# MoE expert loop: order of the overflow-slot preparation for the next expert around the rare full-overflow block, and the count registers of that block

A Trainium2 kernel in Tile, reviewed for correctness before it was run.

## The reference

~~~python
import math
import jax, jax.numpy as jnp
from jax import lax
import numpy as np
D_MODEL = 1024
BATCH = 1
SEQ = 256
DEPTH = 1
CHUNK = 64
A_HEADS = 8
A_LATENT = 128
IDX_HEADS = 8
IDX_DIM = 64
TOPK_KEYS_MAX = 256
A_QBLOCK = 64
REL_BUCKETS = 32
REL_MAX_DIST = 128
SSM_D_INNER = 1024
SSM_HEADDIM = 64
SSM_HEADS = SSM_D_INNER // SSM_HEADDIM
SSM_GROUPS = 4
SSM_STATE = 128
SSM_CONV = 4
SSM_CONV_DIM = SSM_D_INNER + 2 * SSM_GROUPS * SSM_STATE
DT_MIN = 0.001
DT_MAX = 0.1
N_EXPERTS = 32
TOPK_EXPERTS = 4
D_FF_EXPERT = D_MODEL
SWIGLU_LIMIT = 7.0
SWIGLU_ALPHA = 1.702
MOE_BLOCK = 256
DEEPNORM_ALPHA = (2.0 * DEPTH) ** 0.25
DEEPNORM_BETA = (8.0 * DEPTH) ** -0.25
LN_EPS = 1e-5
IN_SPLITS = (A_HEADS * A_LATENT, A_LATENT, IDX_HEADS * IDX_DIM, IDX_DIM, IDX_HEADS,
             SSM_D_INNER, SSM_CONV_DIM, SSM_HEADS, D_MODEL, D_MODEL)
D_IN_PROJ = sum(IN_SPLITS)
kernel_name = "hybrid_dsa_ssd_moe_streaming_block"
def layer_norm(x, eps=LN_EPS):
    x32 = x.astype(jnp.float32)
    mu = jnp.mean(x32, -1, keepdims=True)
    var = jnp.mean(jnp.square(x32 - mu), -1, keepdims=True)
    return ((x32 - mu) * lax.rsqrt(var + eps)).astype(x.dtype)
def rms_norm(x, w, eps=LN_EPS):
    x32 = x.astype(jnp.float32)
    y = x32 * lax.rsqrt(jnp.mean(jnp.square(x32), -1, keepdims=True) + eps)
    return y.astype(x.dtype) * w
def t5_bucket(rel):
    half = REL_BUCKETS // 2
    max_exact = half // 2
    ret = (rel > 0).astype(jnp.int32) * half
    n = jnp.abs(rel)
    nf = jnp.maximum(n, 1).astype(jnp.float32)
    large = max_exact + (jnp.log(nf / max_exact) / math.log(REL_MAX_DIST / max_exact)
                         * (half - max_exact)).astype(jnp.int32)
    large = jnp.minimum(large, half - 1)
    return ret + jnp.where(n < max_exact, n, large)
def sparse_indexed_attention(q, kv, iq, ik, iw, rel_bias):
    bsz, seq = kv.shape[0], kv.shape[1]
    n_sel = min(TOPK_KEYS_MAX, seq // 4)
    n_blk = seq // A_QBLOCK
    key_chunk = jnp.arange(seq, dtype=jnp.int32) // CHUNK
    q_pos = jnp.arange(seq, dtype=jnp.int32).reshape(n_blk, A_QBLOCK)
    def blocks(a):
        return jnp.swapaxes(a.reshape(bsz, n_blk, A_QBLOCK, *a.shape[2:]), 0, 1)
    gather_keys = jax.vmap(lambda a, i: a[i])
    def one_block(args):
        qb, iqb, iwb, pos = args
        q_chunk = pos // CHUNK
        idx = jnp.einsum('bqhd,bsd->bqhs', iqb, ik) * IDX_DIM ** -0.5
        score = jnp.einsum('bqhs,bqh->bqs', jax.nn.relu(idx), iwb).astype(jnp.float32)
        admissible = key_chunk[None, :] <= q_chunk[:, None]
        score = jnp.where(admissible[None], score, -jnp.inf)
        _, sel = lax.top_k(score, n_sel)
        kv_sel = gather_keys(kv, sel)
        logits = jnp.einsum('bqhc,bqkc->bqhk', qb, kv_sel).astype(jnp.float32) * A_LATENT ** -0.5
        bias = rel_bias[t5_bucket(sel - pos[None, :, None])].astype(jnp.float32)
        logits = logits + jnp.transpose(bias, (0, 1, 3, 2))
        valid = (sel // CHUNK) <= q_chunk[None, :, None]
        logits = jnp.where(valid[:, :, None, :], logits, -jnp.inf)
        probs = jax.nn.softmax(logits, axis=-1).astype(kv.dtype)
        return jnp.einsum('bqhk,bqkc->bqhc', probs, kv_sel)
    out = lax.map(one_block, (blocks(q), blocks(iq), blocks(iw), q_pos))
    return jnp.swapaxes(out, 0, 1).reshape(bsz, seq, A_HEADS * A_LATENT)
def segsum(a):
    t = a.shape[-1]
    cs = jnp.cumsum(a, axis=-1)
    d = cs[..., :, None] - cs[..., None, :]
    return jnp.where(jnp.tril(jnp.ones((t, t), dtype=bool)), d, -jnp.inf)
def ssd_mixer(z, xbc, dt_raw, conv_w, conv_b, dt_bias, a_log, d_skip, norm_w):
    bsz, seq = xbc.shape[0], xbc.shape[1]
    n_ch = seq // CHUNK
    hpg = SSM_HEADS // SSM_GROUPS
    xbc = lax.conv_general_dilated(xbc, conv_w[:, None, :], window_strides=(1,),
                                   padding=((SSM_CONV - 1, 0),),
                                   dimension_numbers=('NWC', 'WIO', 'NWC'),
                                   feature_group_count=SSM_CONV_DIM) + conv_b
    xbc = jax.nn.silu(xbc)
    xs, bm, cm = jnp.split(xbc, [SSM_D_INNER, SSM_D_INNER + SSM_GROUPS * SSM_STATE], axis=-1)
    xs = xs.reshape(bsz, n_ch, CHUNK, SSM_GROUPS, hpg, SSM_HEADDIM)
    bm = bm.reshape(bsz, n_ch, CHUNK, SSM_GROUPS, SSM_STATE)
    cm = cm.reshape(bsz, n_ch, CHUNK, SSM_GROUPS, SSM_STATE)
    dt = jax.nn.softplus((dt_raw + dt_bias).astype(jnp.float32))
    a = -jnp.exp(a_log.astype(jnp.float32))
    dt = dt.reshape(bsz, n_ch, CHUNK, SSM_GROUPS, hpg)
    a_dt = jnp.transpose(dt * a.reshape(SSM_GROUPS, hpg), (0, 3, 4, 1, 2))
    xdt = xs * dt[..., None]
    a_cs = jnp.cumsum(a_dt, axis=-1)
    lmat = jnp.exp(segsum(a_dt))
    cb = jnp.einsum('bclgn,bcsgn->bcgls', cm, bm)
    y_diag = jnp.einsum('bcgls,bgrcls,bcsgrp->bclgrp', cb, lmat, xdt)
    decay_states = jnp.exp(a_cs[..., -1:] - a_cs)
    states = jnp.einsum('bclgn,bgrcl,bclgrp->bcgrpn', bm, decay_states, xdt)
    chunk_decay = jnp.exp(a_cs[..., -1])
    def step(h, inp):
        st, dec = inp
        return h * dec[..., None, None] + st, h
    h0 = jnp.zeros((bsz, SSM_GROUPS, hpg, SSM_HEADDIM, SSM_STATE), states.dtype)
    _, prev = lax.scan(step, h0, (jnp.swapaxes(states, 0, 1), jnp.moveaxis(chunk_decay, -1, 0)))
    prev = jnp.swapaxes(prev, 0, 1)
    y_off = jnp.einsum('bclgn,bcgrpn,bgrcl->bclgrp', cm, prev, jnp.exp(a_cs))
    y = y_diag + y_off + xs * d_skip.reshape(SSM_GROUPS, hpg)[:, :, None]
    y = y.reshape(bsz, seq, SSM_D_INNER) * jax.nn.silu(z)
    yg = y.reshape(bsz, seq, SSM_GROUPS, SSM_D_INNER // SSM_GROUPS).astype(jnp.float32)
    yg = yg * lax.rsqrt(jnp.mean(jnp.square(yg), -1, keepdims=True) + LN_EPS)
    return yg.reshape(bsz, seq, SSM_D_INNER).astype(z.dtype) * norm_w
def moe_ffn(u, w_router, b_router, w1, b1, w2, b2):
    bsz, seq, d = u.shape
    n_tok = bsz * seq
    n_asg = n_tok * TOPK_EXPERTS
    xt = u.reshape(n_tok, d)
    logits = (xt @ w_router + b_router).astype(jnp.float32)
    top_val, top_idx = lax.top_k(logits, TOPK_EXPERTS)
    gates = jax.nn.softmax(top_val, axis=-1).astype(u.dtype)
    e_flat = top_idx.reshape(n_asg)
    tok_flat = jnp.arange(n_asg, dtype=jnp.int32) // TOPK_EXPERTS
    g_flat = gates.reshape(n_asg)
    order = jnp.argsort(e_flat)
    e_sorted = e_flat[order]
    counts = jax.ops.segment_sum(jnp.ones((n_asg,), jnp.int32), e_flat, num_segments=N_EXPERTS)
    starts = jnp.cumsum(counts) - counts
    padded = (counts + MOE_BLOCK - 1) // MOE_BLOCK * MOE_BLOCK
    pends = jnp.cumsum(padded)
    pstarts = pends - padded
    dest = pstarts[e_sorted] + jnp.arange(n_asg, dtype=jnp.int32) - starts[e_sorted]
    n_blocks = n_asg // MOE_BLOCK + N_EXPERTS
    n_slots = n_blocks * MOE_BLOCK
    slot_tok = jnp.zeros((n_slots,), jnp.int32).at[dest].set(tok_flat[order])
    slot_gate = jnp.zeros((n_slots,), u.dtype).at[dest].set(g_flat[order])
    block_start = jnp.arange(n_blocks, dtype=jnp.int32) * MOE_BLOCK
    block_expert = jnp.minimum(jnp.sum(block_start[:, None] >= pends[None, :], axis=1), N_EXPERTS - 1)
    def expert_block(acc, inp):
        tok, g, e = inp
        h = xt[tok] @ w1[e] + b1[e]
        gate, up = h[:, :D_FF_EXPERT], h[:, D_FF_EXPERT:]
        gate = jnp.minimum(gate, SWIGLU_LIMIT)
        up = jnp.clip(up, -SWIGLU_LIMIT, SWIGLU_LIMIT)
        act = (up + 1.0) * gate * jax.nn.sigmoid(SWIGLU_ALPHA * gate)
        y = act @ w2[e] + b2[e]
        return acc.at[tok].add(y * g[:, None]), None
    acc, _ = lax.scan(expert_block, jnp.zeros((n_tok, d), xt.dtype),
                      (slot_tok.reshape(n_blocks, MOE_BLOCK), slot_gate.reshape(n_blocks, MOE_BLOCK),
                       block_expert))
    return acc.reshape(bsz, seq, d)
def setup_inputs(seed: int = 0) -> dict:
    key = jax.random.key(seed)
    ks = jax.random.split(key, 28)
    def nrm(k, shape, scale):
        return jax.random.normal(k, shape, jnp.float32) * scale
    u_dt = jax.random.uniform(ks[11], (DEPTH, SSM_HEADS), jnp.float32)
    dt0 = jnp.exp(u_dt * (math.log(DT_MAX) - math.log(DT_MIN)) + math.log(DT_MIN))
    return {
        'x': nrm(ks[0], (BATCH, SEQ, D_MODEL), 1.0),
        'c': nrm(ks[1], (BATCH, D_MODEL), 1.0),
        'w_mod': nrm(ks[2], (DEPTH, D_MODEL, 6 * D_MODEL), 0.5 * D_MODEL ** -0.5),
        'b_mod': nrm(ks[3], (DEPTH, 6 * D_MODEL), 0.02),
        'w_in': nrm(ks[4], (DEPTH, D_MODEL, D_IN_PROJ), D_MODEL ** -0.5),
        'kv_norm_w': 1.0 + nrm(ks[5], (DEPTH, A_LATENT), 0.1),
        'idx_k_norm_w': 1.0 + nrm(ks[6], (DEPTH, IDX_DIM), 0.1),
        'idx_k_norm_b': nrm(ks[7], (DEPTH, IDX_DIM), 0.02),
        'rel_bias': nrm(ks[8], (REL_BUCKETS, A_HEADS), 0.5),
        'conv_w': nrm(ks[9], (DEPTH, SSM_CONV, SSM_CONV_DIM), SSM_CONV ** -0.5),
        'conv_b': nrm(ks[10], (DEPTH, SSM_CONV_DIM), 0.02),
        'dt_bias': dt0 + jnp.log(-jnp.expm1(-dt0)),
        'a_log': jnp.log(jax.random.uniform(ks[12], (DEPTH, SSM_HEADS), jnp.float32, 1.0, 16.0)),
        'd_skip': 1.0 + nrm(ks[13], (DEPTH, SSM_HEADS), 0.1),
        'ssm_norm_w': 1.0 + nrm(ks[14], (DEPTH, SSM_D_INNER), 0.1),
        'w_proj_a': nrm(ks[15], (DEPTH, A_HEADS * A_LATENT, D_MODEL), (A_HEADS * A_LATENT) ** -0.5),
        'w_proj_b': nrm(ks[16], (DEPTH, SSM_D_INNER, D_MODEL), SSM_D_INNER ** -0.5),
        'w_out': nrm(ks[17], (DEPTH, D_MODEL, D_MODEL), DEEPNORM_BETA * D_MODEL ** -0.5),
        'ln1_g': 1.0 + nrm(ks[18], (DEPTH, D_MODEL), 0.1),
        'ln1_b': nrm(ks[19], (DEPTH, D_MODEL), 0.02),
        'w_router': nrm(ks[20], (DEPTH, D_MODEL, N_EXPERTS), D_MODEL ** -0.5),
        'b_router': nrm(ks[21], (DEPTH, N_EXPERTS), 0.01),
        'w1': nrm(ks[22], (DEPTH, N_EXPERTS, D_MODEL, 2 * D_FF_EXPERT), D_MODEL ** -0.5),
        'b1': nrm(ks[23], (DEPTH, N_EXPERTS, 2 * D_FF_EXPERT), 0.02),
        'w2': nrm(ks[24], (DEPTH, N_EXPERTS, D_FF_EXPERT, D_MODEL), DEEPNORM_BETA * D_FF_EXPERT ** -0.5),
        'b2': nrm(ks[25], (DEPTH, N_EXPERTS, D_MODEL), 0.02),
        'ln2_g': 1.0 + nrm(ks[26], (DEPTH, D_MODEL), 0.1),
        'ln2_b': nrm(ks[27], (DEPTH, D_MODEL), 0.02),
    }
def reference(x, c, w_mod, b_mod, w_in, kv_norm_w, idx_k_norm_w, idx_k_norm_b, rel_bias,
              conv_w, conv_b, dt_bias, a_log, d_skip, ssm_norm_w, w_proj_a, w_proj_b, w_out,
              ln1_g, ln1_b, w_router, b_router, w1, b1, w2, b2, ln2_g, ln2_b):
    bsz, seq, _ = x.shape
    split_at = np.cumsum(IN_SPLITS)[:-1].tolist()
    for l in range(DEPTH):
        mod = jax.nn.silu(c) @ w_mod[l] + b_mod[l]
        shift1, scale1, gate1, shift2, scale2, gate2 = [m[:, None, :] for m in jnp.split(mod, 6, axis=-1)]
        u = layer_norm(x) * (1.0 + scale1) + shift1
        proj = u @ w_in[l]
        q_a, kv_a, iq, ik, iw, z, xbc, dt_raw, g_a, g_b = jnp.split(proj, split_at, axis=-1)
        q_a = q_a.reshape(bsz, seq, A_HEADS, A_LATENT)
        kv_a = rms_norm(kv_a, kv_norm_w[l])
        iq = iq.reshape(bsz, seq, IDX_HEADS, IDX_DIM)
        ik = layer_norm(ik) * idx_k_norm_w[l] + idx_k_norm_b[l]
        iw = iw * IDX_HEADS ** -0.5
        o_a = sparse_indexed_attention(q_a, kv_a, iq, ik, iw, rel_bias)
        o_b = ssd_mixer(z, xbc, dt_raw, conv_w[l], conv_b[l], dt_bias[l], a_log[l],
                        d_skip[l], ssm_norm_w[l])
        merged = jax.nn.sigmoid(g_a) * (o_a @ w_proj_a[l]) + jax.nn.sigmoid(g_b) * (o_b @ w_proj_b[l])
        x = layer_norm(DEEPNORM_ALPHA * x + gate1 * (merged @ w_out[l])) * ln1_g[l] + ln1_b[l]
        u2 = layer_norm(x) * (1.0 + scale2) + shift2
        y = moe_ffn(u2, w_router[l], b_router[l], w1[l], b1[l], w2[l], b2[l])
        x = layer_norm(DEEPNORM_ALPHA * x + gate2 * y) * ln2_g[l] + ln2_b[l]
    return x
_drawn_inputs = setup_inputs
def setup_inputs(seed=0):
    import zlib
    import numpy as np
    out = dict(_drawn_inputs(seed))
    spreads = {}
    factors = {'b_mod': 4.306,
     'kv_norm_w': 8.0,
     'idx_k_norm_w': 8.0,
     'idx_k_norm_b': 8.0,
     'rel_bias': 7.255,
     'conv_b': 8.0,
     'd_skip': 8.0,
     'ssm_norm_w': 6.309,
     'ln1_b': 2.698,
     'b_router': 38.697,
     'b1': 26.738,
     'b2': 8.0,
     'ln2_b': 3.132}
    for name, (base, spread) in spreads.items():
        noise = np.random.default_rng([zlib.crc32(name.encode()), seed]).standard_normal(out[name].shape)
        drawn = base * np.exp(spread * noise) if base else spread * noise
        out[name] = __import__('jax').numpy.asarray(drawn.astype(out[name].dtype))
    for name, factor in factors.items():
        out[name] = (out[name] * factor).astype(out[name].dtype)
    return out
~~~

## The kernel before

This version deadlocked:

~~~text
DeadlockException: Deadlock detected!
Tile sT2_4781 (needed by I-4741, BassTileConditionalBlock from kernel.py::1476) is waiting for a slot of tag 'sT2' (without tag= or offset=, a tile's tag is its name) of pool 'moe' (bufs=1); all of that tag's slots are held by sT2_4679.
If the tiles on a line above must be live at the same time, raise bufs= for their tag or give some of them another tag.
  line 1538, in kernel: arrays = build(nc, inputs)
  line 1531, in build: with tile.TileContext(nc) as tc:
~~~

Parts that the change does not touch are left out, as marked.

~~~python
import math
from contextlib import ExitStack
import numpy as np
import concourse.bass as bass
import concourse.tile as tile
from concourse import mybir
from concourse._compat import with_exitstack
F32 = mybir.dt.float32
F32R = mybir.dt.float32r
BF = mybir.dt.bfloat16
I32 = mybir.dt.int32
AF = mybir.ActivationFunctionType
OP = mybir.AluOpType
AX = mybir.AxisListType
PSUM = bass.MemoryType.PSUM
P = 128
D = 1024
S = 256
KD = 8
NH = 8
NE = 32
EPS = 1e-5
SWIGLU_LIMIT = 7.0
SWIGLU_ALPHA = 1.702
ALPHA = 2.0 ** 0.25
BIG = 1e30
GONE = -3e38
C_Q, C_KV, C_IQ, C_IK, C_Z, C_XBC, C_DT, C_GA, C_GB = 0, 1024, 1152, 1664, 1736, 2760, 4808, 4824, 5848
UNIT = 2048
RING_A = 4
RING_B = 9
RING_C = 4
EARLY = 4
# ... lines 34 to 39 left out
DQ = 2
UG = (1, 3, 5)
SPL = 0
HW = {1: 2, 2: 2, 3: 2, 4: 6}
WARM = [0, 4, 16, 8, 1]
NA = 512
NB = 768
MARK = 0
MSB = (1, 3, 5, 6, 7)
MSZ = (0, 1, 2)
MSF = (1, 2, 3, 4, 5)
MSG = (0, 1, 2)
W512 = 5
M = 64
FULL = 3 * M
LATE = 2
def shape_constants():
# ... lines 57 to 62 left out
    iota = np.tile(np.concatenate([p % 32 + 1, p % 64 + 1]).astype(f32)[None, :], (P, 1))
# ... lines 64 to 80 left out
def kernel_body(ctx, tc, A, out, dbg=None):
# ... lines 82 to 85 left out
    V = nc.vector
    G = nc.gpsimd
    def dump(name, ap):
        if dbg is not None and (dbg is True or name in dbg):
            t = nc.dram_tensor("dbg_" + name, ap.shape, ap.dtype, kind="ExternalOutput").ap()
# ... lines 91 to 93 left out
    const = ctx.enter_context(tc.tile_pool(name="const", bufs=1))
    ring_a = ctx.enter_context(tc.tile_pool(name="ring_a", bufs=1))
    ring_b = ctx.enter_context(tc.tile_pool(name="ring_b", bufs=1))
    dram = ctx.enter_context(tc.tile_pool(name="dram", bufs=1, space=bass.MemoryType.DRAM))
    mstack = ExitStack()
    mgp = mstack.enter_context(tc.tile_pool(name="mgp", bufs=1, side="right"))
    fstack = ExitStack()
    fp = fstack.enter_context(tc.tile_pool(name="front", bufs=1))
    ps = fstack.enter_context(tc.tile_pool(name="fps", bufs=1, space=PSUM))
    def ring_tile():
        return ring_a.tile([P, UNIT], F32, name="wa", bufs=RING_A)
# ... lines 105 to 116 left out
    cst = const.tile([P, 544], F32, name="cst")
# ... lines 118 to 123 left out
    x_t = const.tile([P, 2, D], F32, name="x_t")
    n2 = const.tile([P, 2, D], F32, name="n2")
    modT = const.tile([P, 48], F32, name="modT")
    b1s = const.tile([96, 2048], BF, name="b1s")
    mod_d = dram.tile([3, 4, 512], F32, name="mod_d")
    epst = const.tile([P, 1], F32, name="epst")
    V.memset(epst, EPS)
    identb = const.tile([P, P], BF, name="identb")
    V.tensor_copy(identb, ident)
    zb = const.tile([P, P], BF, name="zb")
    G.memset(zb, 0.0)
    onesb = const.tile([P, P], BF, name="onesb")
# ... lines 136 to 138 left out
    def ln_stats(pool, src, n):
        nch = (n + 511) // 512
        st = pool.tile([P, nch, 6], F32, name="ln_st", bufs=2)
        for i in range(nch):
            V.bn_stats(out=st[:, i, :], in_=src[:, i * 512:min(n, (i + 1) * 512)])
        mv = pool.tile([P, 4], F32, name="ln_mv", bufs=4)
# ... lines 145 to 148 left out
    def b8f(nm, dt=F32):
        return ring_b.tile([P, UNIT], dt, name=nm, tag="wb", bufs=RING_B)
    def b8(nm, dt=F32):
        return b8f(nm, dt).rearrange("p (k s) -> p k s", k=KD)
    def w512(nm):
        return fp.tile([P, 512], F32, name=nm, tag="w512", bufs=W512)
    def w256(nm):
        return fp.tile([P, S], F32, name=nm, tag="w256", bufs=4)
    def pj():
        return ps.tile([P, 512], F32, name="pj", bufs=3)
    def pm():
        return ps.tile([P, 512], F32, name="pm", bufs=3)
    def ptr():
        return ps.tile([P, 512], F32, name="ptr", bufs=2)
    ones = fp.tile([P, P], F32, name="ones")
# ... lines 164 to 166 left out
    prmT = fp.tile([P, 104], F32, name="prmT")
    cT = fp.tile([P, KD], F32, name="cT")
# ... lines 169 to 172 left out
    def mod_bias(part):
        bm = fp.tile([P, 512], F32, name="bm")
        for j in range(4):
            o = part * 2048 + j * 512
            nc.scalar.dma_start(bm[32 * j:32 * j + 32, :], bcast_rows(b_mod[o:o + 512], 32))
        bms.append(bm)
    mps = {}
    def mod_load(part, k, tile_fn=ring_tile):
        return load_rows(w_mod[k * P:(k + 1) * P, part * 2048:(part + 1) * 2048], tile_fn)
    macc = {}
    def mod_step_v(part, k):
        w = mod_load(part, k)[:, 0, :]
        if k == 0:
            macc[part] = mgp.tile([P, UNIT], F32, name="macc%d" % part, tag="mgT%d" % part)
# ... lines 187 to 197 left out
    def mod_step(part, k, w=None):
        if k == 0:
            mps[part] = pm()
        w = mod_load(part, k) if w is None else w
        for j in range(4):
            mm(mps[part][32 * j:32 * j + 32, :], lhsT=cT[:, k:k + 1].to_broadcast([P, 32]),
# ... lines 204 to 245 left out
    def after(ins, blk):
        tc.add_manual_dep(ins.ins, blk, mybir.DependencyInfo(mybir.DependencyClass.NoSync, mybir.DependencyReason.DATA),
# ... lines 248 to 259 left out
    def w_parts():
        return [mgp.tile([P, KD * P], F32R, name=nm, bufs=3) for nm in ("wh", "wl")]
    def half_split(w, eng=None):
        wh, wl = (v.rearrange("p (k m) -> p k m", k=4) for v in w_parts())
        spl_n[0] += 1
        split(w, wh, wl, eng or (G if spl_n[0] % 2 == 0 else V))
        return wh, wl
    def half_prod(t, h, parts, ns=(0, 1, 2)):
# ... lines 268 to 280 left out
    for q in range(4):
        mwa.append(mod_half_load(0, q))
        if q < 2:
            nc.sync.dma_start(x_t[:, q, :], A["x"][0, q * P:(q + 1) * P, :])
# ... lines 285 to 323 left out
    dtb = fp.tile([P, 2], F32, name="dtb")
    relb = fp.tile([32, NH], F32, name="relb")
    t5 = b8f("t5")[0:32, 0:384]
    cst2 = fp.tile([P, 512], F32, name="cst2")
    cst3 = b8f("cst3")[:, 0:384]
    kvw = fp.tile([P, P], F32, name="kvw")
    ikw = fp.tile([P, 2, 64], F32, name="ikw")
    dskip = fp.tile([P, 8], F32, name="dskip")
# ... lines 332 to 357 left out
    def prod(o, src, xh, xl, m=P, parts=None):
        wh, wl = parts or split_w(src, m)
        for k in range(KD):
            for i, (a, b) in enumerate(((wh, xh), (wh, xl), (wl, xh))):
# ... lines 362 to 390 left out
    warm(xt[3], HW[4], j)
    bmh.append(mod_half_bias(1))
    modulate_u(0, parts0)
    mph = pm()
    macch = mgp.tile([P, UNIT], F32, name="macch", tag="mgT1")[:, 0:1024]
    for q in range(4):
        if q >= 2:
            mwb.append(mod_half_load(1, q))
        if q < 3:
            parts = half_split(xw[0, q]) if q else parts0
# ... lines 401 to 453 left out
    def rel_bias():
        rps = pm()
        relw = fp.tile([32, P], F32, name="relw")
# ... lines 457 to 460 left out
        r_d = dram.tile([P, 8, 385], F32, name="r_d")
# ... lines 462 to 486 left out
    acol = fp.tile([P, 2], F32, name="acol")[96:112, :]
# ... lines 488 to 507 left out
    dtT = fp.tile([P, 2, 64], F32, name="dtT")
# ... lines 509 to 513 left out
    ncs = fp.tile([P, 2, 16], F32, name="ncs")
    suf = fp.tile([P, 16], F32, name="suf")
    c3 = fp.tile([96, 384], BF, name="c3")
    G.memset(c3, 0.0)
    sel3 = fp.tile([96, 16], BF, name="sel3")
# ... lines 519 to 521 left out
    mask3b = fp.tile([P, 384], BF, name="mask3b")
# ... lines 523 to 555 left out
    kvn = fp.tile([P, 2, P], F32, name="kvn")
    kvT = fp.tile([P, S], F32, name="kvT")
    ikT = fp.tile([P, S], F32, name="ikT")
    wq = fp.tile([P, 2, NH], F32, name="wq")
# ... lines 560 to 574 left out
    def b1_split():
# ... lines 576 to 582 left out
        b1_d = dram.tile([3, P, 512], BF, name="b1_d")
# ... lines 584 to 586 left out
    def kv_chain(tt):
# ... lines 588 to 590 left out
        st = fp.tile([P, 4], F32, name="kst", bufs=2)
# ... lines 592 to 603 left out
        ikx = fp.tile([P, 3, 64], F32, name="ikx")
# ... lines 605 to 623 left out
    def ssd_a(b):
        g = b // 2
        if b % 2 == 0:
            cb = fp.tile([P, 384], F32, name="cb", bufs=2)
# ... lines 628 to 632 left out
        for hh in range(2):
# ... lines 634 to 638 left out
            lm = fp.tile([P, 384], F32, name="lm", bufs=3)
# ... lines 640 to 655 left out
    def m_step():
        if mdone:
            mod_done(mdone.pop())
        if msteps:
# ... lines 660 to 663 left out
            if k == KD - 1:
                if F4:
                    mdone.append(part)
                else:
                    mod_done(part)
# ... lines 669 to 691 left out
    def idx_mm(tt):
        nk = (tt + 1) * P
        off = S - nk
        sco = fp.tile([P, S], F32, name="sco", bufs=2)[:, 0:nk]
# ... lines 696 to 710 left out
    def topk(tt):
        sco = scos[tt]
        m8 = fp.tile([P, 8], F32, name="m8", bufs=2)
# ... lines 714 to 770 left out
    mgTh = mgp.tile([P, UNIT], F32R, name="mgTh", tag="mgT1").rearrange("p (k s) -> p k s", k=KD)
    mgTl = mgp.tile([P, UNIT], F32R, name="mgTl", tag="mgT2").rearrange("p (k s) -> p k s", k=KD)
    def p_merge(cg, pr):
        wp, xh, xl = ("w_proj_b", obTh, obTl) if cg == C_GB else ("w_proj_a", oaTh, oaTl)
        w = load_rows(A[wp][0][:, pr * 256:(pr + 1) * 256])
        if cg == C_GA and pr == MARK:
            last_slab.append(last_ins[0])
        t = pj()
        for a in range(2):
# ... lines 780 to 789 left out
    def att_a(tt, hg):
# ... lines 791 to 802 left out
        sm = fp.tile([P, 3, 4], F32, name="sm", bufs=2)
# ... lines 804 to 865 left out
    NR = RING_A + RING_B + RING_C
    ring_i = [0]
    def ring2():
# ... lines 869 to 872 left out
        if EARLY + RING_A <= i < EARLY + RING_A + RING_C:
            return ring_c.tile([P, UNIT], F32, name="wc", bufs=RING_C)
# ... lines 875 to 910 left out
    wrm = lnp.tile([P, KD, NE], F32, name="wrm")
    nc.scalar.dma_start(wrt, A["w_router"][0].rearrange("(k p) e -> p k e", p=P))
    ws = rwt[:, 256:384].rearrange("p (j e) -> p j e", j=4)
    wsb = lnp.tile([P, 4, NE], F32, name="wsb")
    wv4 = rwt[:, 384:416].rearrange("p (j k) -> p j k", j=4)
    sc2 = const.tile([P, KD], F32, name="sc2")
# ... lines 917 to 968 left out
    ring_c = ctx.enter_context(tc.tile_pool(name="ring_c", bufs=1, reuse_waits="tile"))
    rstack = ExitStack()
    ps = rstack.enter_context(tc.tile_pool(name="ops", bufs=1, space=PSUM, reuse_waits="tile"))
    l36 = const.tile([P, 2, 36], F32, name="l36")
    mskb = const.tile([P, 2, NE], BF, name="mskb")
    rm8 = const.tile([P, 2, 8], F32, name="rm8")
    for j in range(4):
        G.memset(l36[:, :, 32 + j:33 + j], -(2.0 ** (100 + j)))
    po = [[ps.tile([P, 512], F32, name="po%d%d" % (tt, hf)) for hf in range(2)] for tt in range(2)]
    st1 = lnp.tile([P, 2, 4, 6], F32, name="st1")
    pw = ps.tile([P, 512], F32, name="pw")
    pr = ps.tile([P, 512], F32, name="pr")
# ... lines 981 to 995 left out
    lgt = lnp.tile([P, 2, 2, NE], F32, name="lgt")
    mv1, mv2 = ([lnp.tile([P, 6], F32, name="ln_mv", bufs=4) for _ in range(2)] for _ in range(2))
    stb = [lnp.tile([P, 2, 6], F32, name="st2", bufs=2) for _ in range(2)]
# ... lines 999 to 1013 left out
    def route_turn(tt, k0, n):
        t = ps.tile([P, 512], F32, name="pt", bufs=2)
# ... lines 1016 to 1058 left out
    def top4():
        l, m8 = [l36[:, tt, 0:NE] for tt in range(2)], [rm8[:, tt, :] for tt in range(2)]
        rk = [lnp.tile([P, 36], F32, name="rk", bufs=2) for _ in range(2)]
# ... lines 1062 to 1071 left out
    for hf in range(2):
        wos = []
        for kk in range(2):
            w = load_rows(A["w_out"][0][kk * 512:(kk + 1) * 512, hf * 512:(hf + 1) * 512])
            for a in range(2):
# ... lines 1077 to 1083 left out
                split(w[:, a * 2:a * 2 + 2, :], wh, wl, G if hf and a else V)
                wos.append((wh, wl))
                if hf == 0:
                    for i in range(2):
# ... lines 1088 to 1108 left out
    aggr(mv1[0], st1[:, 0])
    last_mm(1, slice(0, 256))
    t0 = route_turn(0, 4, 4)
    route_copy(0, 4, 4, t0)
    norm_a(0, 0, NA)
    stats_rs(mv1[0])
    norm_g(0, NA)
    add_a(1, 512, 768)
    norm_b(0, 0, NA)
    bn1(1, 512, 768)
    bn2(0, 0)
    last_mm(1, slice(256, 512))
    add_a(1, 768, 1024)
    bn1(1, 768, 1024)
    t1 = route_turn(1, 0, 4)
    route_copy(1, 0, 4, t1)
    route_mm(0, range(WARM[1]))
    dummies(WARM[0])
    t1 = route_turn(1, 4, 4)
    route_mm(0, range(WARM[1], 8))
    aggr(mv1[1], st1[:, 1])
    route_copy(1, 4, 4, t1)
    bn2(0, 1)
    norm_a(1, 0, NB)
    aggr(mv2[0], stb[0])
    stats_rs(mv1[1])
    norm_g(1, NB)
    logit_a(0)
    norm_b(1, 0, NB)
    logit_b(0)
    stats_rs(mv2[0])
    bn2(1, 0)
    second_apply(0)
    route_mm(1, range(8))
    dummies(WARM[2])
    logit_a(1)
    logit_c(0)
    logit_b(1)
    bn2(1, 1)
    aggr(mv2[1], stb[1])
    logit_c(1)
    stats_rs(mv2[1])
    second_apply(1)
    top4()
    dump("x1", x_t)
    dump("n2", n2)
    rstack.close()
    mstack.close()
    mp = ctx.enter_context(tc.tile_pool(name="moe", bufs=1, side="right", reuse_waits="tile"))
    ps = ctx.enter_context(tc.tile_pool(name="mps", bufs=1, space=PSUM, reuse_waits="tile"))
    load_more(NR - EARLY)
    acc = [[ps.tile([P, 512], F32, name="acc%d%d" % (tt, hf)) for hf in range(2)] for tt in range(2)]
    X = [ps.tile([P, 512], F32, name="px%d" % i) for i in range(2)]
    Y = [ps.tile([P, 512], F32, name="py%d" % i) for i in range(2)]
    gates = mp.tile([P, 2, NE], F32, name="gates")
    posm = mp.tile([P, 2, NE], F32, name="posm")
    gp = mp.tile([P, 2, NE, 3], BF, name="gp")
    cnt = mp.tile([P, NE + 1], I32, name="cnt")
    trsb = mp.tile([P, P], BF, name="trsb")
    G.tensor_copy(trsb, trs)
    selc = mp.tile([96, NE], BF, name="selc")
    for j in range(3):
        G.tensor_copy(selc[32 * j:32 * j + 32, :], ident[0:32, 0:32])
    t = X[0]
    spe(mm, t[:, 0:32], lhsT=trsb, rhs=mskb[:, 0, :], start=True, stop=True, skip_group_check=True)
    spe(mm, t[:, 32:64], lhsT=trsb, rhs=mskb[:, 1, :], start=True, stop=False, skip_group_check=True)
    spe(mm, t[:, 32:64], lhsT=onesb, rhs=mskb[:, 0, :], start=False, stop=True, skip_group_check=True)
    spe(mm, t[:, 64:96], lhsT=onesb, rhs=mskb[:, 0, :], start=True, stop=False, skip_group_check=True)
    spe(mm, t[:, 64:96], lhsT=onesb, rhs=mskb[:, 1, :], start=False, stop=True, skip_group_check=True)
    for tt in range(2):
        for nh in range(2):
            spe(mm, acc[tt][nh], lhsT=zb, rhs=identb[:, None, :].to_broadcast([P, 4, P]), start=True, stop=False,
                skip_group_check=True)
    pw = Y[1]
    dummies(WARM[4])
    sv(V.scalar_tensor_tensor, flat(posm), t[:, 0:64], 1.0, flat(mskb), op0=OP.add, op1=OP.mult)
    most = mp.tile([P, 1], F32, name="most")
    sv(V.tensor_reduce, out=most, in_=t[:, 64:96], axis=AX.X, op=OP.max)
    sv(V.scalar_tensor_tensor, most, t[:, 64:65], float(FULL - M), most, op0=OP.add, op1=OP.max)
    sv(V.tensor_copy, cnt[:, 0:NE], t[:, 64:96])
    sv(V.tensor_copy, cnt[:, NE:NE + 1], most)
    dump("posm", posm)
    dump("cnt", cnt)
    def buf(nm, shape, dt=F32, bufs=1, tag=None):
        return mp.tile([P] + shape, dt, name=nm, tag=tag or nm, bufs=bufs)
    go = [buf("go%d" % i, [512]) for i in range(2)]
    so = buf("so", [256])
    aT = buf("aT", [512])
    aTs = {2: buf("aT2", [512]), 3: buf("aT3", [512])}
    xos = {2: buf("xo2", [KD, M]), 3: buf("xo3", [KD, M])}
    xo = xos[2]
    yo = [buf(nm, [512], F32R) for nm in ("yho", "ylo")]
    b1v = b1s.rearrange("p (g c) -> p g c", g=2)
    LOW = {2: M, 3: 2 * M, 4: FULL}
    def onehot(oh, e, io, base):
        for tt in range(2):
            if base:
                V.tensor_scalar(oh[:, tt, :], io, float(base), posm[:, tt, e:e + 1], op0=OP.add, op1=OP.is_equal)
            else:
                V.tensor_scalar(oh[:, tt, :], io, posm[:, tt, e:e + 1], None, op0=OP.is_equal)
    def gather(oh, x, k0, t, m):
        n = 512 // m
        for i in range(n):
            for tt in range(2):
                mm(t[:, i * m:(i + 1) * m], lhsT=n2[:, tt, cut(k0 + i)], rhs=oh[:, tt, :], start=(tt == 0),
                   stop=(tt == 1), skip_group_check=True)
        ks = slice(k0, k0 + n)
        o = x[:, ks, :]
        V.tensor_tensor(o, t.rearrange("p (a s) -> p a s", a=n), sc2[:, ks].unsqueeze(2).to_broadcast([P, n, m]),
                        op=OP.mult)
        G.tensor_tensor(o, o, sh2[:, ks].unsqueeze(2).to_broadcast([P, n, m]), op=OP.add)
    def slots(e, oh, t, nm, bufs):
        sT, gs = buf("sT" + nm, [2, P], F32R, bufs), buf("gs" + nm, [1], F32, bufs)
        tb = t.bitcast(BF)
        for tt in range(2):
            tr(tb[:, tt * P:(tt + 1) * P], oh[:, tt, :], identb)
        for tt in range(2):
            mm(t[:, 256:259], lhsT=oh[:, tt, :], rhs=gp[:, tt, e, :], start=(tt == 0), stop=(tt == 1),
               skip_group_check=True)
        V.tensor_copy(flat(sT), tb[:, 0:256])
        V.tensor_reduce(out=gs, in_=t[:, 256:259], axis=AX.X, op=OP.add)
        return sT, gs
    def swiglu(h, spare=None):
        gu, sg = spare or (buf("gu", [512], bufs=2), buf("sgm", [256]))
        w = 256
        gt, ut = gu[:, 0:w], gu[:, w:2 * w]
        V.tensor_scalar(gt, h[:, 0:w], SWIGLU_LIMIT, None, op0=OP.min)
        sg = sg[:, 0:w]
        act(sg, gt, AF.Sigmoid, scale=SWIGLU_ALPHA)
        V.tensor_scalar(ut, h[:, w:2 * w], -SWIGLU_LIMIT, SWIGLU_LIMIT, op0=OP.max, op1=OP.min)
        V.scalar_tensor_tensor(ut, ut, 1.0, gt, op0=OP.add, op1=OP.mult)
        V.tensor_tensor(ut, ut, sg, op=OP.mult)
        return ut
    def first_bias(e, h, phs=(0, 1)):
        for c in range(2 * phs[0], 2 * phs[-1] + 2):
            j = c % 2 * M
            mm(h[c // 2][j:j + M, :], lhsT=selc[:, e:e + 1].to_broadcast([96, M]),
               rhs=b1v[:, :, c * 256:c * 256 + 256], start=True, stop=False, skip_group_check=True)
    def first_mm(w, x, h, k, phs=(0, 1)):
        for c in range(2 * phs[0], 2 * phs[-1] + 2):
            j = c % 2 * M
            mm(h[c // 2][j:j + M, :], lhsT=x[:, k, 0:M], rhs=w[:, :, c * 256:c * 256 + 256], start=False,
               stop=(k == KD - 1), skip_group_check=True)
    def turn(u, h, a, i=0):
        for c in range(2):
            tr(h[:, cut(c)], u[:, cut(c)], ident)
        act(a[:, i * 256:i * 256 + 256], h[:, 0:256], AF.Copy)
    def second_mm(w, y, a, k):
        j = k % 2
        b = k // 4 * 256 + k % 2 * P + k % 4 // 2 * M
        mm(y[M * j:M * j + M, :], lhsT=a[:, b:b + M], rhs=w, start=(k < 2), stop=(k >= KD - 2), skip_group_check=True)
    def w2_part(e, k, nh):
        if e < NE - 1:
            return wt[e * 12 + KD + k // 2][:, k % 2, nh * 512:(nh + 1) * 512]
        return wt[e * 12 + KD + nh * 2 + k // 4][:, k % 4, :]
    def scale_y(y, gs, v=None):
        v = v or [buf(nm, [512], F32R, 2) for nm in ("yh", "yl")]
        act(v[0], y, AF.Copy, scale=gs)
        V.scalar_tensor_tensor(v[1], y, gs, v[0].bitcast(F32), op0=OP.mult, op1=OP.subtract)
        return v
    def scatter(nh, sT, v):
        for tt in range(2):
            for y in v:
                mm(acc[tt][nh], lhsT=sT[:, tt, :], rhs=y, start=False, stop=False, skip_group_check=True)
    counts = {}
    def load_count(e):
        counts[e] = nc.values_load(cnt[0:1, e:e + 1], min_val=0, max_val=256)
    more = {}
    def put_hot(e, io, base, nm, bufs=1):
        o = buf("hp" + nm, [2, P], BF, bufs)
        onehot(o, e, io, base)
        return o
    def more_in(e, p):
        g = buf("hgo", [2, M])
        onehot(g, e, iota64[:, 0:M], LOW[p])
        put = put_hot(e, iota64, LOW[p], "o")
        gather(g, xos[p], 0, X[1], M)
        more[e, p] = slots(e, put, Y[1], str(p), 1)
    def more_first(e, p, ph):
        h = X[1], Y[1]
        first_bias(e, h, (ph,))
        for k in range(KD):
            first_mm(wt[e * 12 + k], xos[p], h, k, (ph,))
        if ph:
            turn(go[0], h[0], aTs[p], 0)
        u = swiglu(h[ph], (go[ph], so))
        if ph:
            turn(u, h[1], aTs[p], 1)
    def more_second(e, p, nhs):
        ys = X[1], Y[1]
        st, gv = more[e, p]
        v = None
        for nh in nhs:
            for k in range(KD):
                second_mm(w2_part(e, k, nh), ys[nh], aTs[p], k)
            if v:
                scatter(nhs[0], st, v)
            v = scale_y(ys[nh], gv, yo)
        scatter(nhs[-1], st, v)
    def if_more(e, p, f, *a):
        if e or f is more_rest:
            with tc.If(counts[e] > LOW[p]):
                f(e, p, *a)
    def more_a(e, p):
        for ph in range(2):
            if_more(e, p, more_first, ph)
    def more_rest(e, p):
        rest(e, p, dws[0])
    dws = []
    def rest(e, p, dw):
        g = buf("hgo", [2, M])
        onehot(g, e, iota64[:, 0:M], LOW[p])
        gather(g, xo, 0, X[1], M)
        sg = slots(e, put_hot(e, iota64, LOW[p], "o"), Y[1], "2", 1)
        h, a = (X[0], Y[0]), aTs[2]
        first_bias(e, h)
        for k in range(KD):
            nc.sync.dma_start(dw, w1[e, cut(k), :])
            first_mm(dw.rearrange("p (g c) -> p g c", g=2), xo, h, k)
        for i in range(2):
            turn(swiglu(h[i], (go[i], so)), h[i], a, i)
        y = X[1], Y[1]
        for q in range(4):
            v = dw.rearrange("p (a n) -> p a n", n=D)
            nc.sync.dma_start(v, w2[e, q * 256:(q + 1) * 256, :].rearrange("(a p) n -> p a n", p=P))
            for k in range(2 * q, 2 * q + 2):
                for nh in range(2):
                    second_mm(v[:, k % 2, nh * 512:(nh + 1) * 512], y[nh], a, k)
        for nh in range(2):
            scatter(nh, sg[0], scale_y(y[nh], sg[1], yo))
    def gate_values():
        for tt in range(2):
            m8 = rm8[:, tt, :]
            nm = buf("rnm", [4], bufs=2)
            V.tensor_scalar(nm[:, 0:1], m8[:, 0:1], -1.0, None, op0=OP.mult)
            ex = xo[:, 2, tt * NE:(tt + 1) * NE]
            act(ex, l36[:, tt, 0:NE], AF.Exp, bias=nm[:, 0:1])
            V.tensor_tensor(ex, ex, mskb[:, tt, :], op=OP.mult)
            V.tensor_reduce(out=nm[:, 1:2], in_=ex, axis=AX.X, op=OP.add)
            V.reciprocal(out=nm[:, 2:3], in_=nm[:, 1:2])
            V.tensor_scalar(gates[:, tt, :], ex, nm[:, 2:3], None, op0=OP.mult)
        dump("gates", gates)
        gr = xo[:, 0:2, 0:NE]
        V.tensor_copy(gp[:, :, :, 0], gates)
        V.tensor_tensor(gr, gates, gp[:, :, :, 0], op=OP.subtract)
        V.tensor_copy(gp[:, :, :, 1], gr)
        V.tensor_tensor(gr, gr, gp[:, :, :, 1], op=OP.subtract)
        V.tensor_copy(gp[:, :, :, 2], gr)
    st2 = buf("st2", [2, 2, 6])
    def res(tt, hf, eng):
        cs = slice(hf * 512, (hf + 1) * 512)
        tmp = ftmp_[0][:, tt, hf * 512:hf * 512 + 512]
        V.tensor_tensor(tmp, acc[tt][hf], fin[0][:, cs], op=OP.mult)
        eng.tensor_tensor(x_t[:, tt, cs], x_t[:, tt, cs], tmp, op=OP.add)
    def res_stats(tt, hf):
        V.bn_stats(out=st2[:, tt, hf, :], in_=x_t[:, tt, hf * 512:(hf + 1) * 512])
    fin, ftmp_ = {}, []
    def fin_split():
        r, o = wt["fin"], ring2()
        fin[0], fin[1] = o[:, 0:D], o[:, D:2 * D]
        ftmp_.append(ring2().rearrange("p (t c) -> p t c", t=2))
        o = ring2()
        fin[2] = o[:, 0:D]
        h = o[:, D:2 * D].bitcast(BF)[0:96, 0:D]
        V.memset(h, 0.0)
        for j in range(3):
            V.tensor_copy(h[32 * j:32 * j + 3, :], r)
            if j < 2:
                V.tensor_tensor(r, r, h[32 * j:32 * j + 3, :], op=OP.subtract)
        fin[3] = h
    def fin_row(i, hf, t):
        cs = slice(hf * 512, (hf + 1) * 512)
        mm(t, lhsT=selc[:, i:i + 1].to_broadcast([96, P]), rhs=fin[3][:, cs], start=True, stop=True,
           skip_group_check=True)
        if hf:
            V.tensor_copy(fin[i][:, cs], t)
        else:
            act(fin[i][:, cs], t, AF.Copy)
    FC = 768, 864
    fmv = [buf("fmv", [6], bufs=2) for _ in range(2)]
    def fin_mv(tt):
        mv = fmv[tt]
        V.bn_aggr(out=mv[:, 0:2], in_=st2[:, tt])
        act(mv[:, 2:3], mv[:, 1:2], AF.Sqrt, bias=epst)
    def fin_a(tt):
        a = x_t[:, tt, 0:FC[tt]]
        V.scalar_tensor_tensor(a, a, fmv[tt][:, 0:1], fin[1][:, 0:FC[tt]], op0=OP.subtract, op1=OP.mult)
    def fin_nb(tt):
        mv = fmv[tt]
        V.reciprocal(out=mv[:, 3:4], in_=mv[:, 2:3])
        V.scalar_tensor_tensor(mv[:, 4:5], mv[:, 0:1], -1.0, mv[:, 3:4], op0=OP.mult, op1=OP.mult)
    def fin_b(tt):
        mv, fc = fmv[tt], FC[tt]
        a, b = x_t[:, tt, 0:fc], x_t[:, tt, fc:]
        act(b, b, AF.Identity, bias=mv[:, 4:5], scale=mv[:, 3:4])
        G.tensor_tensor(b, b, fin[1][:, fc:], op=OP.mult)
        G.tensor_tensor(b, b, fin[2][:, fc:], op=OP.add)
        V.scalar_tensor_tensor(a, a, mv[:, 3:4], fin[2][:, 0:fc], op0=OP.mult, op1=OP.add)
        o = out[0, tt * P:(tt + 1) * P, :]
        (nc.scalar if tt else nc.sync).dma_start(o[:, 0:fc], a)
        nc.sync.dma_start(o[:, fc:], b)
    order_all = ctx.enter_context(tc.manual_schedule())
    xg, hg = {}, {}
    def pair_hots(q):
        hg[q] = buf("hg", [2, 2, M])
        xg[q] = buf("xg", [KD, 2 * M], bufs=2)
        for i in range(2):
            onehot(hg[q][:, :, i, :], 2 * q + i, iota64[:, 0:M], 0)
    def pair_gather(q, half):
        gather(hg[q].rearrange("p t e s -> p t (e s)"), xg[q], 4 * half, X[1], 2 * M)
    def xs(e):
        o = e % 2 * M
        return xg[e // 2][:, :, o:o + M]
    pair_hots(0)
    pair_gather(0, 0)
    pair_gather(0, 1)
    late = []
    load_count(0)
    for e in range(NE):
        last = e == NE - 1
        q = e // 2 + 1
        if q < NE // 2 and e % 2 == 0:
            pair_hots(q)
        put = put_hot(e, iota64, 0, "")
        h, y = (X[0], Y[0]), (X[1], Y[1])
        first_bias(e, h)
        for k in range(KD):
            first_mm(wt[e * 12 + k], xs(e), h, k)
            if k == 1 and e == 0:
                gate_values()
            if e == 0:
                load_more(1)
            if k == 1 and last:
                for v in late:
                    scatter(*v)
                for i in range(3):
                    for hf in range(2):
                        fin_row(i, hf, (X[1], Y[1])[hf])
        us = [swiglu(t) for t in h]
        more_a(e, 2)
        if not last:
            for v in late:
                scatter(*v)
            if q < NE // 2:
                pair_gather(q, e % 2)
        sT, gs = slots(e, put, Y[1], "", 1)
        more_a(e, 3)
        if e:
            load_more(KD)
        for ph in range(2):
            turn(us[ph], h[ph], aT, ph)
        if not last:
            for k in range(KD):
                for nh in range(2):
                    second_mm(w2_part(e, k, nh), y[nh], aT, k)
            late = [(nh, sT, scale_y(y[nh], gs)) for nh in range(2)]
            load_count(e + 1)
            for p in (2, 3):
                if_more(e, p, more_second, (0, 1))
            for p in (2, 3):
                if_more(e + 1, p, more_in)
            load_more(3 if e == LATE else 4)
        if e == 0:
            V.tensor_scalar(flat(x_t), flat(x_t), ALPHA, None, op0=OP.mult)
        if e == LATE:
            dw = ring2()
            worst = nc.values_load(cnt[0:1, NE:NE + 1], min_val=0, max_val=512)
            with tc.If(worst > FULL):
                dws.append(dw)
                for i in range(NE):
                    load_count(i)
                    for p in (2, 3, 4) if i == 0 else (4,):
                        if_more(i, p, more_rest)
        if e == NE - 3:
            gTs = flat(xo)[0:32, :]
            b2s = wt["b2"]
            for tt in range(2):
                t = (X[0], Y[0])[tt]
                tr(t[0:32, 0:P], gates[:, tt, :], ident)
                V.tensor_copy(gTs[:, tt * P:(tt + 1) * P], t[0:32, 0:P])
            for tt in range(2):
                for nh in range(2):
                    mm(acc[tt][nh], lhsT=gTs[:, tt * P:(tt + 1) * P], rhs=b2s[:, nh * 512:(nh + 1) * 512], start=False,
                       stop=False, skip_group_check=True)
            load_more(1)
        if e == NE - 2:
            fin_split()
    e = NE - 1
    for nh in range(2):
        for k in range(KD):
            second_mm(w2_part(e, k, nh), y[nh], aT, k)
        v = scale_y(y[nh], gs)
        for p in (2, 3):
            if_more(e, p, more_second, (nh,))
        scatter(nh, sT, v)
        if nh == 0:
            for tt in range(2):
                res(tt, 0, G)
                res_stats(tt, 0)
    res(0, 1, V)
    res_stats(0, 1)
    res(1, 1, G)
    fin_mv(0)
    fin_a(0)
    fin_nb(0)
    res_stats(1, 1)
    fin_mv(1)
    fin_b(0)
    fin_a(1)
    fin_nb(1)
    fin_b(1)
_INS = ['x', 'c', 'w_mod', 'b_mod', 'w_in', 'kv_norm_w', 'idx_k_norm_w', 'idx_k_norm_b', 'rel_bias', 'conv_w', 'conv_b',
        'dt_bias', 'a_log', 'd_skip', 'ssm_norm_w', 'w_proj_a', 'w_proj_b', 'w_out', 'ln1_g', 'ln1_b', 'w_router',
        'b_router', 'w1', 'b1', 'w2', 'b2', 'ln2_g', 'ln2_b']
def build(nc, inputs, dbg=None):
    arrays = {}
    aps = {}
    items = [(n, np.ascontiguousarray(np.asarray(inputs[n]))) for n in _INS] + list(shape_constants().items())
    for name, a in items:
        arrays["in_" + name] = a
        aps[name] = nc.dram_tensor("in_" + name, a.shape, mybir.dt.from_np(a.dtype), kind="ExternalInput").ap()
    out = nc.dram_tensor("out", (1, S, D), F32, kind="ExternalOutput").ap()
    with tile.TileContext(nc) as tc:
        kernel_body(tc, aps, out, dbg)
    return arrays
def kernel(**inputs):
    import concourse.bacc as bacc
    from concourse.bass_utils import run_bass_kernel_spmd
    nc = bacc.Bacc("TRN2", target_bir_lowering=False, num_devices=1)
    arrays = build(nc, inputs)
    r = run_bass_kernel_spmd(nc, [arrays], core_ids=[0])
    return r.results[0]["out"]
~~~

## The change

Each expert serves its first 64 tokens in the main path; tokens 65–128 and 129–192 go through conditional passes whose gather and slot matrices are prepared one expert ahead. At expert `LATE` a rarely taken block handles whatever the passes cannot, reusing the pass-2 tiles. The change prepares expert `LATE + 1` after that block instead of before it, so `sT2`, `gs2` and `xo` are free while the block runs. The block now loads its counts into local values, so `counts` keeps what the main loop loaded.

~~~diff
--- before.py
+++ after.py
@@ -1305,17 +1305,17 @@
                 scatter(nhs[0], st, v)
             v = scale_y(ys[nh], gv, yo)
         scatter(nhs[-1], st, v)
     def if_more(e, p, f, *a):
-        if e or f is more_rest:
+        if e:
             with tc.If(counts[e] > LOW[p]):
                 f(e, p, *a)
     def more_a(e, p):
         for ph in range(2):
             if_more(e, p, more_first, ph)
-    def more_rest(e, p):
-        rest(e, p, dws[0])
-    dws = []
+    def more_in_both(e):
+        for p in (2, 3):
+            if_more(e, p, more_in)
     def rest(e, p, dw):
         g = buf("hgo", [2, M])
         onehot(g, e, iota64[:, 0:M], LOW[p])
         gather(g, xo, 0, X[1], M)
@@ -1464,22 +1464,23 @@
             late = [(nh, sT, scale_y(y[nh], gs)) for nh in range(2)]
             load_count(e + 1)
             for p in (2, 3):
                 if_more(e, p, more_second, (0, 1))
-            for p in (2, 3):
-                if_more(e + 1, p, more_in)
+            if e != LATE:
+                more_in_both(e + 1)
             load_more(3 if e == LATE else 4)
         if e == 0:
             V.tensor_scalar(flat(x_t), flat(x_t), ALPHA, None, op0=OP.mult)
         if e == LATE:
             dw = ring2()
             worst = nc.values_load(cnt[0:1, NE:NE + 1], min_val=0, max_val=512)
             with tc.If(worst > FULL):
-                dws.append(dw)
                 for i in range(NE):
-                    load_count(i)
+                    n = nc.values_load(cnt[0:1, i:i + 1], min_val=0, max_val=256)
                     for p in (2, 3, 4) if i == 0 else (4,):
-                        if_more(i, p, more_rest)
+                        with tc.If(n > LOW[p]):
+                            rest(i, p, dw)
+            more_in_both(e + 1)
         if e == NE - 3:
             gTs = flat(xo)[0:32, :]
             b2s = wt["b2"]
             for tt in range(2):
~~~

## The check

The check is the build for the chip, then a run in the instruction-level simulator with its race detector on. The run must end, and the outputs must be finite and agree with the reference within bounds. The ways it can end:

A. it passes
B. a data race: two accesses to the same memory (SBUF, PSUM or DRAM) that nothing orders, a PSUM bank conflict among them
C. a semaphore race: a wait that different increments can meet, or an increment or clear that is not ordered with a wait and can change what the wait sees
D. deadlock or hang: instructions wait on each other for ever, whether the build finds the cycle, the simulator stops, or the run times out
E. NaN or inf turns up in an output or on the way
F. wrong values: finite, but they differ from the reference by more than the check allows
G. a read of memory that was never written or still holds another tile's data, or an access out of bounds
H. the build refuses the kernel: no space, an operand or instruction that the hardware rules do not allow, or a check of the builder such as low-precision accumulation
I. the chip stops the program with an error

## The review, before the run

**Slots of `sT2`/`gs2` (bufs=1), the reported deadlock.** At e=2, `more_second(2, 2)` is the last reader of the tiles made at e=1. `rest` then takes `sT2`, and its own `scatter` ends that use. Only afterwards does `more_in_both(e + 1)` take it for expert 3. No holder now waits for a reader behind the block. `hgo` and `hpo` live only inside one `more_in` or `rest`. `go`, `so`, `yo`, `aTs` and `xos` are static. Safe.

**`xo` at LATE.** `rest` gathers into `xo`, and expert 3's `more_in` now overwrites it afterwards. The order is right.

**`counts`.** The old `load_count(i)` inside the block replaced `counts[3]` with a value loaded under a condition. The local `n` removes that. Safe.

**Weight ring (17 slots).** 17 tiles are loaded at the start, 12 in each of e=0 and e=1, and 8+3 at e=2. That makes 52, with 36 consumed, so 16 are live and `dw` is the 17th. `dw` takes the slot of expert 2's last w2 tile, whose readers precede it. Safe.

**PSUM.** The `late` values are copied out of `X[1]`/`Y[1]` by `scale_y` before the conditional blocks reuse those banks. `X[0]`/`Y[0]` are restarted by the next `first_bias`. Scatters accumulate into `acc`, which was opened by the zero matmul. Safe.

**The pass-2/3 arithmetic: least trust.** `swiglu` splits its buffer as `gt, ut = gu[:, 0:w], gu[:, w:2 * w]` with w=256, and returns `ut`. The main path and `rest` pass that returned view to `turn`.

`more_first` runs its two halves in separate conditionals. In the second it calls `turn(go[0], h[0], aTs[p], 0)`. `go[0]` is the whole 512-wide tile, and `turn` reads `u[:, cut(c)]` for c=0,1, which is columns 0–255. Those columns hold `gt`, the clipped gate. The activation sits in columns 256–511. So hidden features 0–511 of every overflow token that `more_first` serves are multiplied by w2 as `min(gate, 7)` instead of `(up+1)*gate*sigmoid(1.702*gate)`. The second half, `turn(u, h[1], ...)`, is right. Everything involved is written and ordered, so no NaN or race would reveal it.

**Does that path run?** 1024 assignments over 32 experts give a mean of 32. The per-expert offset common to all tokens has a standard deviation of about 0.39 from `b_router` and 0.31 from `shift2 @ w_router`, together about 0.5. The token-varying logit has about 1.05. The top-4 threshold is near 1.33, so an offset above about 0.63 gives more than 64 tokens. That is roughly 10% per expert, so about three experts are expected and none in only a few percent of draws.

**Size of the error.** The activation error has rms near 1.2 on half the features. Through w2 that is about 0.5. Times a routing gate near 0.25 and `gate2` near 0.3, it is 0.03–0.04 on outputs of order 1 for each affected token, with larger peaks. The kernel carries gates and y as split sums at near-fp32 accuracy, so this should stand well outside the bounds.

**A second, rarer fault.** At e=29, `more_in(30, 2)` may fill `xo`. Then `gTs = flat(xo)[0:32, :]` writes columns 0–255 on 32 partitions before `more_first(30, 2, ...)` reads them. That damages expert 30's overflow tokens if it has more than 64.

**Remaining doubts.** The scheduler never got past the LATE block before, so later tiles are unproven at build. Tracing `fin_split`'s three ring tiles and the e=29 code showed no cycle. The nested conditionals reuse bufs=1 tags in order, each released inside its own block.

Chances: A 15%, B 3%, C 1%, D 6%, E 1%, F 68%, G 2%, H 3%, I 1%.

Forecast: F

## The result

The version gave wrong values.

~~~text
output 0 (1, 256, 1024): relative error 3.256e-02 (under 2e-2 is asked for); farthest at (0, 218, 249): -0.5843190550804138 for -1.488358974456787
~~~

## The repair

A later version passed the same check. Against the failing version:

~~~diff
--- before.py
+++ after.py
@@ -1284,19 +1284,19 @@
         put = put_hot(e, iota64, LOW[p], "o")
         gather(g, xos[p], 0, X[1], M)
         more[e, p] = slots(e, put, Y[1], str(p), 1)
     def more_first(e, p, ph):
         h = X[1], Y[1]
         first_bias(e, h, (ph,))
         for k in range(KD):
             first_mm(wt[e * 12 + k], xos[p], h, k, (ph,))
         if ph:
-            turn(go[0], h[0], aTs[p], 0)
+            turn(go[0][:, 256:512], h[0], aTs[p], 0)
         u = swiglu(h[ph], (go[ph], so))
         if ph:
             turn(u, h[1], aTs[p], 1)
     def more_second(e, p, nhs):
         ys = X[1], Y[1]
         st, gv = more[e, p]
         v = None
         for nh in nhs:
             for k in range(KD):
~~~

## Why

**The fault.** `swiglu` splits its buffer as `gt, ut = gu[:, 0:w], gu[:, w:2 * w]` with `w = 256`. Columns 0–255 hold `gt`, the clipped gate. Columns 256–511 are overwritten in place by `(ut + 1.0) * gt` and then by `* sg`, and that view is what `return ut` hands back.

The main path transposes the returned view: `us = [swiglu(t) for t in h]`, then `turn(us[ph], h[ph], aT, ph)`. `rest` does the same with `turn(swiglu(h[i], (go[i], so)), h[i], a, i)`.

`more_first` is traced twice, once per `ph`, each in its own conditional block. In the call with `ph` = 0 the returned view is dropped and only the tile `go[0]` carries the result over. In the call with `ph` = 1 the line `turn(go[0], h[0], aTs[p], 0)` picks it up again with the whole 512-column tile. `turn` reads `u[:, cut(c)]` for `c` = 0 and 1, which is columns 0–255. It therefore transposes `gt`.

**The arithmetic.** Phase 0 covers the `c` = 0 and 1 slices of 256, so hidden features 0–511. For every token served by the conditional passes, those features reach `w2` as `min(gate, 7)`. They should arrive as `(up + 1) * min(gate, 7) * sigmoid(1.702 * gate)`. Features 512–1023 are right, because `turn(u, h[1], aTs[p], 1)` uses the fresh return value.

The wrong columns are written, finite and ordered, so neither the race detector nor the NaN fill can object. The wrong rows are scattered into `acc` with the right gate and end in the output. The tool reports a relative error of 3.256e-02 against 2e-2, and an element that differs by about 0.90.

**Where it came from.** The line stands unchanged in the earlier version, whose build stopped with the deadlock, so there it never ran. The change under review moved `more_in_both(e + 1)` behind the `worst > FULL` block and gave that block the local `n`. The version then built and ran to the end. None of those lines cause the wrong values; they let the older line be reached.

**The repair.** One line changes: `turn(go[0][:, 256:512], h[0], aTs[p], 0)`. That slice is exactly the `ut` that `swiglu` returned for phase 0. The two versions differ in nothing else, and the later one passes the same check. The line cures the fault and does not loosen anything.

**What this also shows.** The line sits behind `counts[e] > LOW[p]` with `e` at least 1. Since changing it moved the result inside the bound, at least one expert from 1 to 31 had more than 64 tokens in the test data.

**What is not settled.**
- Which experts overflowed, and whether pass 3 ran at all, is not shown.
- Whether token 218 itself went through a conditional pass is not shown.
- The overlap of `gTs = flat(xo)[0:32, :]` with expert 30's `xo` is still in the passing version. It matters only if expert 30 has more than 64 tokens. Either it has not, or the damage stays under the bound; no run separates the two.
- No run shown tells whether the `worst > FULL` block was taken.

## On a chip

Yes: the instructions name the wrong columns of `go[0]`, so a chip would compute the same wrong activation for tokens of the conditional passes, and nothing in this fault would raise an error. This rests on the code; no run on a chip is shown.

## The review in hindsight

The forecast was right, and so was the cause. The step that decided it was following the result of `swiglu` to every call of `turn`. Two callers pass the returned view; `more_first` passes the whole tile `go[0]`, whose first 256 columns are `gt`. The review then asked whether that branch runs at all and estimated the token counts, which turned a dormant fault into a forecast.

What it concluded from its size estimate was too confident. It put the error at 0.03–0.04 per affected token and said it "should stand well outside the bounds". The tool's relative error for the whole output, which is not the same measure, is 3.256e-02 against a bound of 2e-2, a margin of about 1.6, while the farthest element is off by about 0.90. The bound was not known at that point, and a smaller overflow could have passed.

The second fault it listed, `gTs` written over `xo`, is real in the code but did not decide this result: the passing version still contains it. The review had marked it as conditional on expert 30's count, which was the right reservation.

## What to carry to other kernels

When a helper returns a view into a scratch buffer, check every consumer against that view, above all one that picks the buffer up later by its tile name because the return value was dropped at the end of a conditional block. A wrong slice that has been written and ordered can give finite values, which neither a race detector nor a NaN fill flags; in this run the comparison with the reference showed it. After a deadlock is removed, read the code the build had never let run as if it were new, and work out from the input distribution whether each rarely taken branch will run.
